# A change to a kernel

A Trainium2 kernel in raw Bass. Each change is traced through the code before it is run; then its result is given, and at the end why.

## The inputs

From the reference program:

~~~python
D_MODEL = 1024
BATCH = 1
SEQ = 512
DEPTH = 1
D_MIX = D_MODEL
EPS = 1e-6
GLA_HEADS = 4
GLA_DK = D_MODEL // 32
GLA_DV = D_MODEL // 16
GLA_QK = GLA_HEADS * GLA_DK
GLA_W = GLA_HEADS * GLA_DV
GLA_RANK = 16
GLA_TAU = 16.0
GLA_CHUNK = 64
FNET_GROUPS = 4
FNET_DG = D_MODEL // 16
FNET_W = FNET_GROUPS * FNET_DG
MLA_HEADS = 8
MLA_NOPE = D_MODEL // 16
MLA_ROPE = D_MODEL // 32
MLA_V = D_MODEL // 16
MLA_Q_RANK = D_MODEL // 4
MLA_KV_RANK = D_MODEL // 8
MLA_W = MLA_HEADS * MLA_V
ROPE_THETA = 10000.0
Q_BLOCK = 128
IN_SPLITS = (GLA_QK, GLA_QK, GLA_W, GLA_W, GLA_RANK, GLA_RANK, FNET_W, MLA_Q_RANK, MLA_KV_RANK, MLA_ROPE)
IN_WIDTH = GLA_QK * 2 + GLA_W * 2 + GLA_RANK * 2 + FNET_W + MLA_Q_RANK + MLA_KV_RANK + MLA_ROPE
N_GROUPS = 4
EXPERTS_PER_GROUP = 8
N_EXPERTS = N_GROUPS * EXPERTS_PER_GROUP
TOP_K = 2
D_EXPERT = D_MODEL // 4
kernel_name = "hybrid_gla_fnet_mla_hmoe_encoder"
~~~

The reference program's inputs, by name, type and shape:

~~~text
x: float32 [1, 512, 1024]
positions: int32 [1, 512]
norm1_g: float32 [1, 1024]
w_in: float32 [1, 1024, 1472]
gla_wa_f: float32 [1, 16, 128]
gla_ba_f: float32 [1, 128]
gla_wa_b: float32 [1, 16, 128]
gla_ba_b: float32 [1, 128]
gla_norm_g: float32 [1, 64]
fnet_w: float32 [1, 4, 64, 64]
mla_q_norm_g: float32 [1, 256]
mla_w_uq: float32 [1, 256, 768]
mla_kv_norm_g: float32 [1, 128]
mla_w_ukv: float32 [1, 128, 1024]
w_out: float32 [1, 1024, 1024]
norm2_g: float32 [1, 1024]
moe_w_rg: float32 [1, 1024, 4]
moe_b_rg: float32 [1, 4]
moe_w_re: float32 [1, 1024, 32]
moe_b_re: float32 [1, 32]
moe_w_gate: float32 [1, 32, 1024, 256]
moe_w_up: float32 [1, 32, 1024, 256]
moe_w_down: float32 [1, 32, 256, 1024]
final_norm_g: float32 [1024]
~~~

## The kernel

This version passes the check below. Parts that the changes do not touch are left out, as marked.

~~~python
from contextlib import ExitStack
import numpy as np
import concourse.bass as bass
from concourse import mybir
F32 = mybir.dt.float32
I32 = mybir.dt.int32
ALU = mybir.AluOpType
ACT = mybir.ActivationFunctionType
AX = mybir.AxisListType.X
P = 128
D = 1024
S = 512
T = S // P
C = D // P
EPS = 1e-6
GQ, GK, GV, GG, GA, FU, CQ, CKV, KR, W_IN = 0, 128, 256, 512, 768, 800, 1056, 1312, 1440, 1472
# ... lines 17 to 35 left out
def psum_plan():
    plan, fills, frees = {}, [0] * 8, [0] * 8
    def use(key, bank, readers=1, fill=1):
        fills[bank] += fill
        before = frees[bank]
        frees[bank] += readers
        plan[key] = (bank, fills[bank], before, frees[bank])
    turn = [0]
# ... lines 44 to 57 stand in the diff
            ring(("z", 1))
    for t in range(T):
        ring(("vg", t))
    ring("ckvT")
    for c in range(2):
        ring(("cqT", c))
    for d in range(2):
        ring(("kendT", d))
    for h in range(0, MH, 2):
        ring(("kT", h), readers=2)
    for d in range(2):
        ring(("kv", d, 0))
        ring(("kv", d, 1))
    for t in range(T):
        ring(("V", t))
    ring("krT")
    for t in range(T):
        ring(("qr", t))
        if t % 2:
            for h in range(GH):
                ring(("att", t // 2, h))
    for h in range(0, MH, 2):
        ring(("qn", h), readers=2)
# ... lines 81 to 171 left out
def encoder_kernel(nc, d, out):
    ctx = ExitStack()
    with ctx:
        def sb(name, shape, dt=F32):
            return ctx.enter_context(nc.sbuf_tensor(name, shape, dt))
        def sem(name):
            return ctx.enter_context(nc.semaphore(name))
        PLAN, FILLS, FREES = psum_plan()
        x_v = d["x"].rearrange("b (t p) n -> p (b t) n", p=P)
        out_v = out.rearrange("b (t p) n -> p (b t) n", p=P)
        w_in_v = d["w_in"][0].rearrange("(p c) n -> p c n", c=C)
# ... lines 183 to 186 left out
        x2_d = nc.dram_tensor("x_scratch", (S, D), F32, kind="Internal").ap()
        list_d = nc.dram_tensor("list_scratch", (NE * S, 2), F32, kind="Internal").ap()
        y_d = nc.dram_tensor("y_scratch", (2 * S, D), F32, kind="Internal").ap()
        y_rows = y_d.rearrange("t (h n) -> (t h) n", h=2)
        X = sb("X", [P, T, D])
        MIX = sb("MIX", [P, T, D])
        XT = sb("XT", [P, C * S])
        WO = sb("WO", [P, C * D])
        EW = sb("EW", [P, RING, 3, C * DE])
        G = sb("G", [P, 5632])
        ident = sb("ident", [P, P])
# ... lines 198 to 204 left out
        gain1 = sb("gain1", [P, C])
# ... lines 206 to 231 left out
        xnT = view(XT, 0, (C, S))
# ... lines 233 to 241 left out
        w_out_sb = view(WO, 0, (C, D))
        ew01 = EW[:, 0:2].rearrange("p r w n -> p (r w n)")
        ew23 = EW[:, 2:4].rearrange("p r w n -> p (r w n)")
        w_in_sb = view(ew01, 0, (C, W_IN))
# ... lines 246 to 254 left out
        ckr = view(ew23, 4096, (T, 160))
# ... lines 256 to 287 left out
        gfb = view(G, 4608, (D,))
        sqj = view(G, 3584, (D,))
# ... lines 290 to 298 left out
        xg = [X[:, 2, :], view(WO, 7168, (D,))]
        ovx = MIX[:, 0, :]
        yzero = MIX[:, 3, 512:D]
        onehot_held = [MIX[:, i, 0:512].rearrange("p (t d s) -> p t d s", t=T, d=2) for i in range(2)]
        diag_w1 = MIX[:, 1, 512:D].rearrange("p (t n) -> p t n", t=T)
# ... lines 304 to 309 left out
        dn_at = [EW[:, s, 2] for s in range(RING)] + [WO[:, 2 * C * DE:3 * C * DE], G[:, 0:C * DE],
                                                      X[:, 0:2, :].rearrange("p t n -> p (t n)")]
# ... lines 312 to 321 left out
        ov_s = sb("ov_s", [P, 1], I32)
        junk = MIX[:, 3, :]
        ywide = EW[:, :].rearrange("p r w n -> p (r w n)")
        ypair = view(ywide, 0, (T, 2, D))
        banks = [ctx.enter_context(nc.psum_tensor(f"bank{b}", [P, 512], F32)) for b in range(8)]
# ... lines 327 to 333 stand in the diff
        gate_w_landed = sem("gate_w_landed")
        mla_w_landed = sem("mla_w_landed")
        dft_landed = sem("dft_landed")
        folds_ready = sem("folds_ready")
        fnet_landed = sem("fnet_landed")
# ... lines 339 to 346 left out
        squares_ready = sem("squares_ready")
# ... lines 348 to 440 left out
        def open_bank(key):
            b, _, before, _ = PLAN[key]
            if before:
                nc.tensor.wait_ge(bank_free[b], before)
            return banks[b]
        def close_bank(ins, key):
            ins.then_inc(bank_full[PLAN[key][0]], 1)
        def filled(eng, key):
            b, full, _, _ = PLAN[key]
            eng.wait_ge(bank_full[b], full)
            return banks[b]
        def free_bank(ins, key):
            ins.then_inc(bank_free[PLAN[key][0]], 1)
        def drained(eng, key):
            b, _, _, after = PLAN[key]
            eng.wait_ge(bank_free[b], after)
        def spectrum(i):
            odd, blk, n = i // 2, i % 2, ODD if i // 2 else EVEN
            ps = banks[PLAN[("AB", i)][0]][:, 0:2 * n].rearrange("p (a k) -> p a k", a=2)
# ... lines 460 to 463 left out
        def linker(eng, chain):
            count = [0]
            def link(ins):
                count[0] += 1
                ins.then_inc(chain, 1)
# ... lines 469 to 471 left out
        block = ctx.enter_context(nc.Block())
        @block.sync
        def _(sp):
            sp.dma_start(posi[:, :],
                         d["positions"].rearrange("b (t p) -> p (b t)", p=P),
# ... lines 477 to 484 stand in the diff
                sp.dma_start(wa[g:g + 16, 0, :], d["gla_wa_f"][0]).then_inc(gate_w_landed, 16)
                sp.dma_start(wa[g + 16:g + 32, 1, :], d["gla_wa_b"][0]).then_inc(gate_w_landed, 16)
            for dst, src in ((ba[:, 0:1], d["gla_ba_f"].rearrange("l n -> n l")),
                             (ba[:, 1:2], d["gla_ba_b"].rearrange("l n -> n l")),
                             (gainq[:, :], d["mla_q_norm_g"][0].rearrange("(p c) -> p c", c=2)),
# ... lines 490 to 508 left out
            for b in range(2 * T):
                sp.dma_start(y_d[b * P:(b + 1) * P, :].rearrange("p (h n) -> p h n", h=2),
                             yzero.unsqueeze(1).to_broadcast([P, 2, 512])).then_inc(y_zeroed, 16)
# ... lines 512 to 549 left out
            for t in range(T):
# ... lines 551 to 559 left out
                sp.dma_start(x2_d[t * P:(t + 1) * P, :], X[:, t, :]).then_inc(x2_stored, 16)
# ... lines 561 to 593 left out
            for t in range(T - 1):
                sp.dma_start(X[:, t, :], x2_d[t * P:(t + 1) * P, :]).then_inc(x_back[t], 16)
# ... lines 596 to 619 left out
            for t in range(T - 1):
                sp.wait_ge(out_ready, t + 1)
                sp.dma_start(out_v[:, t, :], X[:, t, :]).then_inc(out_stored, 16)
            for n in range(2):
                sp.wait_ge(out_ready, T + n)
                cols = slice(n * 512, (n + 1) * 512)
                sp.dma_start(out_v[:, T - 1, cols], X[:, T - 1, cols]).then_inc(out_stored, 16)
            sp.wait_ge(out_stored, 16 * (T + 1))
# ... lines 628 to 641 stand in the diff
                    mm = pe.matmul(ps[0:width, :], w_in_sb[:, c, col:col + width], xnT[:, c, :],
                                   start=(c == 0), stop=(c == C - 1))
                close_bank(mm, key)
            def by_token(key, t, col, width):
                ps = open_bank(key)
                for c in range(C):
# ... lines 648 to 659 stand in the diff
            close_bank(pe.matmul(ps[:, :], ones, rdiag, start=True, stop=True), "R")
            by_feature(("pT", 2), GK, 128)
            pe.wait_ge(win_landed[0], 16)
            ps = open_bank(("pT", 0))
            for c in range(C):
                mm = pe.matmul(ps[32 * (c % 4):32 * (c % 4 + 1), :], w_in_sb[:, c, GA:GA + 32], xnT[:, c, :],
# ... lines 666 to 672 stand in the diff
                    drained(pe, ("pT", 0))
                    for dd in range(2):
                        ps = open_bank(("z", dd))
                        close_bank(pe.matmul(ps[:, :], wa[:, dd, :], gaT[:, :], start=True, stop=True), ("z", dd))
            pe.wait_ge(win_landed[2], 16)
            for t in range(T):
                by_token(("vg", t), t, GV, 512)
            pe.wait_ge(latents_ready, 8)
            ps = open_bank("ckvT")
            for t in range(T):
                mm = pe.transpose(ps[:, t * P:(t + 1) * P], ckr[:, t, 0:128], ident[:, :])
            close_bank(mm, "ckvT")
            for c in range(2):
                ps = open_bank(("cqT", c))
                for t in range(T):
                    mm = pe.transpose(ps[:, t * P:(t + 1) * P], ucq[:, t, 256 + c:512:2], ident[:, :])
                close_bank(mm, ("cqT", c))
            pe.wait_ge(gla_ready, 6)
            for dd in range(2):
                ps = open_bank(("kendT", dd))
                for t in range(T):
                    mm = pe.transpose(ps[:, t * P:(t + 1) * P], gexp[:, dd, 0, t * P:(t + 1) * P], ident[:, :])
                close_bank(mm, ("kendT", dd))
            drained(pe, "ckvT")
            pe.wait_ge(mla_w_landed, 32)
            for h in range(0, MH, 2):
                ps = open_bank(("kT", h))
                for u in range(2):
                    mm = pe.matmul(ps[NOPE * u:NOPE * (u + 1), :], w_ukv[:, h + u, 0:NOPE], ckvT, start=True, stop=True)
                close_bank(mm, ("kT", h))
            for dd in range(2):
                drained(pe, ("kendT", dd))
                for odd in range(2):
                    ps = open_bank(("kv", dd, odd))
# ... lines 707 to 712 left out
                    close_bank(mm, ("kv", dd, odd))
            for t in range(T):
                ps = open_bank(("V", t))
                close_bank(pe.matmul(ps[:, :], ckvT[:, t * P:(t + 1) * P], w_ukv[:, :, NOPE:],
                                     start=True, stop=True), ("V", t))
            pe.wait_ge(kr_rot, 1)
            ps = open_bank("krT")
            for t in range(T):
                mm = pe.transpose(ps[0:QD, t * P:(t + 1) * P], krp[:, t, :], ident[:, :])
            close_bank(mm, "krT")
            def within_chunks(dd):
                for h in range(GH):
                    open_bank(("att", dd, h))
                for t in range(T):
                    at = slice(t * P, (t + 1) * P)
                    for h in range(GH):
                        rows = slice(GDK * h, GDK * (h + 1))
                        mm = pe.matmul(banks[PLAN[("att", dd, h)][0]][:, at], kinv[rows, dd, at], qdec[rows, dd, at],
                                       start=True, stop=True)
                        if t == T - 1:
                            close_bank(mm, ("att", dd, h))
            drained(pe, ("cqT", 0))
            drained(pe, ("cqT", 1))
            for t in range(T):
                ps = open_bank(("qr", t))
# ... lines 738 to 740 left out
                close_bank(mm, ("qr", t))
                if t % 2:
                    within_chunks(t // 2)
            for h in range(0, MH, 2):
                ps = open_bank(("qn", h))
# ... lines 746 to 750 left out
                close_bank(mm, ("qn", h))
            pe.wait_ge(fnet_landed, 80)
            ps = open_bank("M")
# ... lines 754 to 757 left out
            close_bank(mm, "M")
# ... lines 759 to 763 left out
            for h in range(GH):
                ps = open_bank(("o", h))
# ... lines 766 to 768 left out
            def transpose_rope(half):
                ps = open_bank(("qrT", half))
                for t in range(T):
                    mm = pe.transpose(ps[:, t * P:(t + 1) * P],
                                      qr[:, t, 4 * half:4 * half + 4, :].rearrange("p h w -> p (h w)"), ident[:, :])
                close_bank(mm, ("qrT", half))
# ... lines 775 to 777 left out
            for dd in range(2):
                for n in range(1, NCH) if dd == 0 else range(NCH - 1):
                    t, u = n // 2, n % 2
                    for h in range(GH):
                        rows = slice(GDK * h, GDK * (h + 1))
                        mm = pe.matmul(banks[PLAN[("o", h)][0]][CHUNK * u:CHUNK * (u + 1), t * GDV:(t + 1) * GDV],
                                       qdec[rows, dd, n * CHUNK:(n + 1) * CHUNK], state[rows, dd, n, :],
                                       start=False, stop=False, skip_group_check=True)
                        if (dd, n) == (1, NCH - 2):
                            close_bank(mm, ("o", h))
            pe.wait_ge(dft_landed, 16)
            pe.wait_ge(folds_ready, 2)
            for i in range(4):
                ps = open_bank(("AB", i))
# ... lines 792 to 796 left out
                close_bank(mm, ("AB", i))
            def scores(i):
                ps = open_bank(("S", i))
                tq, h = attention_item(i)[0:2]
                close_bank(pe.matmul(ps[:, :], qT[0:QD, h, tq * P:(tq + 1) * P], kT[0:QD, h, :],
# ... lines 802 to 814 left out
            for t in range(T):
                ps = open_bank(("fy", t))
# ... lines 817 to 820 left out
                close_bank(mm, ("fy", t))
            for t in range(T):
                drained(pe, ("V", t))
            def out_part(t, n, first, last):
                ps = open_bank(("out", t, n)) if first == 0 else banks[PLAN[("out", t, n)][0]]
                for c in range(first, last):
                    mm = pe.matmul(ps[:, :], xnT[:, c, t * P:(t + 1) * P], w_out_sb[:, c, n * 512:(n + 1) * 512],
# ... lines 828 to 830 left out
                if last == C:
                    close_bank(mm, ("out", t, n))
# ... lines 833 to 877 left out
            for step in OUT_ORDER:
# ... lines 879 to 905 left out
                elif kind == "pick":
# ... lines 907 to 913 left out
                    if t == 0 and n == 1:
                        pe.wait_ge(squares_ready, SQ2 + 2 * T)
# ... lines 916 to 958 left out
            def transpose_h(par):
                return pe.transpose(banks[6 + par][:, 0:P], hg[:, par], ident[:, :])
            def down(place, par):
                bank = banks[4 + par]
# ... lines 963 to 973 left out
            def expert(e):
# ... lines 975 to 998 left out
                if e == 2:
                    pe.wait_ge(list_loaded, 32)
                    pe.wait_ge(hg_ready, 2)
                    ps = open_bank("listT")
                    pe.transpose(ps[:, 0:NE], lst[:, 0::2], ident[0:NE, 0:NE])
                    close_bank(pe.transpose(ps[:, NE:2 * NE], lst[:, 1::2], ident[0:NE, 0:NE]), "listT")
# ... lines 1005 to 1023 left out
                if e == NE - 3:
                    pe.wait_ge(xe_ready, NE - 1)
                    pe.wait_ge(onehot_ready, 2 * T)
                    for i in range(2):
                        for t in range(T):
                            mm = pe.transpose(banks[i][:, t * P:(t + 1) * P],
                                              onehot_held[i][:, t].rearrange("p d s -> p (d s)"), ident[:, :])
# ... lines 1031 to 1033 left out
            def last_x(n):
                pe.matmul(banks[sum_bank(T - 1)[n]][:, :], ident[:, :], X[:, T - 1, n * 512:(n + 1) * 512],
                          start=True, stop=False)
            def held_rows(t, i, start, last=False):
                for n in range(2):
                    rows = slice(BLOCK * n, BLOCK * (n + 1))
                    mm = pe.matmul(banks[sum_bank(t)[n]][:, :], slots_held[i][rows, t * P:(t + 1) * P], Y[rows, i],
# ... lines 1041 to 1059 left out
            with pe.If(pe.value_load(nmax[0:1, 0:1]) > BLOCK):
                pe.wait_ge(y_ready, NE)
                pe.nop().then_inc(ov_y, 1)
                with pe.Fori(0, NE * OVB) as n:
                    pe.wait_ge(ov_sc, n + 1)
                    for c in range(C):
                        mm = pe.transpose(banks[c // 4][:, c % 4 * P:(c % 4 + 1) * P], ovx[:, c:D:C], ident[:, :])
# ... lines 1067 to 1079 left out
            def rank_rows(t, r, weight, n, last=True):
                pe.wait_ge(pair_landed[t][r], 16)
                return pe.matmul(banks[sum_bank(t)[n]][:, :], weight, ypair[:, t, r, n * 512:(n + 1) * 512],
# ... lines 1083 to 1100 left out
        def _(act):
            link = linker(act, act_chain)
            norms = [0]
            act.dma_start(ident[:, :], d["c_ident"]).then_inc(ident_landed, 16)
            act.dma_start(small[:, :], d["c_small"]).then_inc(first_landed, 16)
            act.dma_start(gain1[:, :], d["norm1_g"][0].rearrange("(p c) -> p c", c=C)).then_inc(first_landed, 16)
            def root_guess(dst, src):
                norms[0] += 1
                act.wait_ge(var_ready, norms[0])
                link(act.activation(dst, src, ACT.Ln))
                act.activation(dst, dst, ACT.Exp, scale=-0.5).then_inc(guess_ready, 1)
            act.preload_act_table_set("natural_log_exp_and_others")
            def square_x(t):
# ... lines 1114 to 1127 stand in the diff
            act.activation(ropet[:, 0], ropet[:, 0], ACT.Sin).then_inc(tables_ready, 1)
            act.activation(ropet[:, 1], ropet[:, 1], ACT.Sin).then_inc(tables_ready, 1)
            act.preload_act_table_set("natural_log_exp_and_others")
            def copy_ckr(t):
                ps = filled(act, ("ckr", t))
# ... lines 1133 to 1156 stand in the diff
                free_bank(act.activation(vg[:, t, :], ps[:, :], ACT.Copy, scale=stat[:, 8 + t:9 + t]), ("vg", t))
            for t in range(T):
                drained(act, ("vg", t))
            ps = filled(act, "ckvT")
            act.wait_ge(consts_landed, 16 * N_CONSTS)
            free_bank(act.activation(ckvT, ps[:, :], ACT.Copy, scale=gainkv[:, 0:1]), "ckvT")
            for h in range(0, MH, 2):
                ps = filled(act, ("kT", h))
                free_bank(act.activation(kT[0:NOPE, h, :], ps[0:NOPE, :], ACT.Copy), ("kT", h))
            for t in range(0, T, 2):
                ps = filled(act, ("V", t))
                free_bank(act.activation(V[:, t, :], ps[:, :], ACT.Copy), ("V", t))
            ps = filled(act, "krT")
            free_bank(act.activation(kT[NOPE:QD, 0, :], ps[NOPE:QD, :], ACT.Copy), "krT")
            for t in range(T):
                ps = filled(act, ("qr", t))
                free_bank(act.activation(qr[:, t].rearrange("p h w -> p (h w)"), ps[:, 0:MH * ROPE],
                                         ACT.Copy, scale=float(QD) ** -0.5), ("qr", t))
# ... lines 1175 to 1178 left out
            for h in range(0, MH, 2):
                ps = filled(act, ("qn", h))
                free_bank(act.activation(qT[0:NOPE, h, :], ps[0:NOPE, :], ACT.Copy, scale=float(QD) ** -0.5), ("qn", h))
            ps = filled(act, "M")
            act.activation(fM[:, 0:2].rearrange("p a b n -> p (a b n)"), ps[:, :], ACT.Copy)
            free_bank(act.activation(fM[:, 2].rearrange("p b n -> p (b n)"), ps[:, 2 * P:], ACT.Copy, scale=-1.0), "M")
            for h in range(0, MH, 2):
                ps = filled(act, ("qrT", h // 4))
                rows = slice(ROPE * (h % 4), ROPE * (h % 4 + 1))
                free_bank(act.activation(qT[NOPE:QD, h, :], ps[rows, :], ACT.Copy), ("qrT", h // 4))
            for h in range(GH):
                ps = filled(act, ("o", h))
                act.activation(osq[:, h], ps[:, 0:T * GDV], ACT.Square).then_inc(squares_ready, 1)
            root_guess(rgla[:, 1], rgla[:, 0])
            for i in (0, 2):
                filled(act, ("AB", i))
                low, ps, high, mirrored = spectrum(i)
                act.activation(high, mirrored, ACT.Copy)
                free_bank(act.activation(low, ps, ACT.Copy), ("AB", i))
            def copy_fy(t):
                ps = filled(act, ("fy", t))
                free_bank(act.activation(MIX[:, t, 256:512], ps[:, 0:256], ACT.Copy), ("fy", t))
            def exponent(i):
                ps = filled(act, ("S", i))
                act.wait_ge(neg_max, i + 1)
                if i >= 4:
                    act.wait_ge(bank_full[PLAN[("PT", i - 4)][0]], PLAN[("PT", i - 4)][1])
# ... lines 1206 to 1211 left out
            for i in range(T * MH + 3):
                if EARLY <= i < T * MH:
                    exponent(i)
                if i == MIX_TURN:
                    for c in range(0, 4, 2):
                        ps = filled(act, ("mT", c))
                        free_bank(act.activation(xnT[:, c, :], ps[:, :], ACT.Copy), ("mT", c))
                j = i - 3
                if j >= 0:
# ... lines 1221 to 1224 left out
                    free_bank(act.activation(probsT[:, g, u, :, tile * P:(tile + 1) * P],
                                             ps[:, :].rearrange("p (k n) -> p k n", k=T), ACT.Copy), ("PT", j))
            for step in SIDE_ORDER:
                kind, t = step[0:2]
                if kind == "out":
                    n = step[2]
                    drained(act, step)
                    act.activation(banks[1][:, :], X[:, t, n * 512:(n + 1) * 512], ACT.Square,
                                   scale=float(D) ** -0.5, accum_out=rn2[:, t, 4 * n:4 * n + 1]).then_inc(squares_ready, 1)
                    act.wait_ge(squares_ready, SQ2 + 2 * t + n + 1)
                elif kind == "norm":
                    root_guess(rn2[:, t, 2:3], rn2[:, t, 1:2])
                elif kind == "T":
                    for q in range(2):
                        ps = filled(act, ("x2T", t, q))
                        free_bank(act.activation(xnT[:, 4 * q:4 * q + 4, t * P:(t + 1) * P],
                                                 ps[:, :].rearrange("p (c n) -> p c n", c=4), ACT.Copy), ("x2T", t, q))
                elif kind == "Lf":
                    ps = filled(act, step)
                    if t >= 2:
                        act.wait_ge(bank_full[PLAN[("L", t - 2)][0]], PLAN[("L", t - 2)][1])
                    else:
                        act.wait_ge(list_filled, 32)
                    free_bank(act.activation(lf[t % 2], ps[:, 0:P], ACT.Copy), step)
# ... lines 1249 to 1257 left out
            act.activation(xg[0][:, 512:D], banks[1][:, :], ACT.Copy).then_inc(picked, 1)
            def copy_half(half):
                for j in range(4):
                    c = 4 * half + j
                    ins = act.activation(xeT[:, c], banks[half][:, j * P:(j + 1) * P], ACT.Copy, scale=gain2[:, c:c + 1])
                return ins
            act.wait_ge(xe_full, 2)
            copy_half(1).then_inc(xe_ready, 1)
            def expert(e):
# ... lines 1267 to 1269 left out
                act.activation(hs[:, e % 2], banks[2 + e % 2][:, 0:P], ACT.Silu).then_inc(silu_done, 1)
# ... lines 1271 to 1273 left out
            for e in range(NE):
                expert(e)
                if e == 0:
                    act.wait_ge(weights_ready, 1)
                    act.wait_ge(scattered, 16 * 2 * T)
                    for i in range(2):
# ... lines 1280 to 1282 left out
                        act.dma_start(lst[i * PAIRS:(i + 1) * PAIRS, :].rearrange("p (a n) -> p a n", a=2),
                                      first.unsqueeze(1).to_broadcast([PAIRS, 2, 2 * BLOCK])).then_inc(list_loaded, 16)
                if e % 2 == 1 and e < NE - 2:
                    copy_tokens((e + 1) // 2)
                if e == NE - 3:
                    for i in range(2):
                        act.wait_ge(slots_full, i + 1)
                        act.activation(slots_held[i], banks[i][:, :], ACT.Copy).then_inc(slots_ready, 1)
            act.wait_ge(nmax_ready, 1)
            with act.If(act.value_load(nmax[0:1, 0:1]) > BLOCK):
                act.wait_ge(y_ready, NE)
                with act.Fori(0, NE * OVB) as n:
# ... lines 1295 to 1298 left out
                    act.activation(hs[:, 0], banks[2][:, 0:P], ACT.Silu).then_inc(ov_silu, 1)
            act.preload_act_table_set("natural_log_exp_and_others")
            def square_sum(n):
                act.wait_ge(sum_full, T + n)
                act.activation(sqj[:, 0:512], banks[sum_bank(T - 1)[n]][:, :], ACT.Square,
                               accum_out=stat[:, 48 + T - 1:48 + T] if n == 0 else tail_sq).then_inc(squares_ready, 1)
                act.wait_ge(squares_ready, SQ3 + T + n)
            for t in range(T - 1):
                act.wait_ge(x3_ready, 2 * t + 2)
                act.activation(sqj, X[:, t, :], ACT.Square, accum_out=stat[:, 48 + t:49 + t]).then_inc(squares_ready, 1)
                act.wait_ge(squares_ready, SQ3 + t + 1)
# ... lines 1310 to 1315 left out
        def _(dve):
            link = linker(dve, dve_chain)
            norms = [0]
            def variance(dst, ss, n):
                dve.tensor_scalar(dst, ss, 1.0 / n, EPS, ALU.mult, ALU.add).then_inc(var_ready, 1)
                norms[0] += 1
            def refine(guess, var, tmp, count=None):
                dve.wait_ge(guess_ready, count or norms[0])
# ... lines 1324 to 1330 stand in the diff
            link(dve.tensor_copy(posf[:, :], posi[:, :]))
            link(dve.tensor_tensor(ang, posf[:, :].unsqueeze(2).to_broadcast([P, T, HALF]),
                                   small[:, 49:65].unsqueeze(1).to_broadcast([P, T, HALF]), ALU.mult))
            link(dve.tensor_scalar(kk, ang, float(1.0 / (2.0 * np.pi)), MAGIC, ALU.mult, ALU.add))
            link(dve.tensor_scalar(kk, kk, MAGIC, None, ALU.subtract))
            for part in TWO_PI_PARTS:
                link(dve.scalar_tensor_tensor(ang, kk, -part, ang, ALU.mult, ALU.add))
# ... lines 1338 to 1346 stand in the diff
            refine(stat[:, 8:12], stat[:, 4:8], stat[:, 12:16])
            for t in range(T):
                dve.tensor_scalar(rdiag[:, t * P:(t + 1) * P], ident[:, :], stat[:, 8 + t:9 + t], None,
                                  ALU.mult).then_inc(rstd_ready, 1)
            ps = filled(dve, "R")
            free_bank(dve.tensor_copy(rrow, ps[:, :]), "R")
            drained(dve, "R")
            ps = filled(dve, ("pT", 1))
            free_bank(dve.scalar_tensor_tensor(qg, ps[:, :], float(GDK) ** -0.5, rrow, ALU.mult, ALU.mult), ("pT", 1))
            ps = filled(dve, ("pT", 2))
            free_bank(dve.tensor_tensor(kg, ps[:, :], rrow, ALU.mult), ("pT", 2))
            ps = filled(dve, ("pT", 0))
            free_bank(dve.tensor_tensor(gaT[:, :], ps[:, :], rrow, ALU.mult), ("pT", 0))
# ... lines 1360 to 1370 left out
            for dd in range(2):
# ... lines 1372 to 1377 left out
                else:
                    link(dve.tensor_copy(tot[:, dd], ends))
                    link(dve.tensor_tensor(la[:, dd], la[:, dd], cum[:, dd], ALU.subtract))
                    dve.tensor_tensor(cum[:, dd].rearrange("p (n s) -> p n s", s=CHUNK),
                                      la[:, dd].rearrange("p (n s) -> p n s", s=CHUNK),
                                      tot[:, dd].unsqueeze(2).to_broadcast([P, NCH, CHUNK]), ALU.add).then_inc(decay_sum, 1)
            copy_ucq(1)
            for dd in range(2):
                dve.wait_ge(decay_exp, 3 * dd + 3)
                if dd == 0:
                    drained(dve, ("pT", 1))
                    drained(dve, ("pT", 2))
# ... lines 1390 to 1392 left out
                dve.tensor_tensor(gexp[:, dd, 0].rearrange("p (n s) -> p n s", s=CHUNK),
                                  kinv[:, dd].rearrange("p (n s) -> p n s", s=CHUNK),
                                  dec[:, dd].unsqueeze(2).to_broadcast([P, NCH, CHUNK]), ALU.mult).then_inc(gla_ready, 1)
            copy_ucq(2)
            copy_ucq(3)
            dve.wait_ge(squares_ready, T + 8)
# ... lines 1399 to 1402 left out
            for t in range(T):
# ... lines 1404 to 1406 left out
                dve.tensor_scalar(ckr[:, t, 0:128], ckr[:, t, 0:128], stat[:, 36 + t:37 + t], None,
# ... lines 1408 to 1420 left out
            for dd in range(2):
                ps = [filled(dve, ("kv", dd, odd)) for odd in range(2)]
                order = range(NCH - 1) if dd == 0 else range(NCH - 1, 0, -1)
                for i, n in enumerate(order):
                    to = n + 1 if dd == 0 else n - 1
                    kv = ps[n % 2][:, n // 2 * GDV:(n // 2 + 1) * GDV]
                    if i == 0:
                        ins = dve.tensor_copy(state[:, dd, to, :], kv)
                    else:
                        ins = dve.scalar_tensor_tensor(state[:, dd, to, :], state[:, dd, n, :], dec[:, dd, n:n + 1], kv,
                                                       ALU.mult, ALU.add)
                    if i < NCH - 3:
                        link(ins)
                    else:
                        free_bank(ins, ("kv", dd, n % 2))
# ... lines 1436 to 1440 left out
            for dd in range(2):
                for h in range(GH):
# ... lines 1443 to 1445 left out
                    free_bank(dve.copy_predicated(att[:, :, h, :], mask[:, dd, :].unsqueeze(1).to_broadcast([P, T, P]),
# ... lines 1447 to 1451 left out
            for t in range(T):
                dve.tensor_tensor(vg[:, t, 256:512].rearrange("p (h v) -> p h v", h=GH),
                                  sgt[:, t].rearrange("p (h v) -> p h v", h=GH),
                                  gain_gla[:, :].unsqueeze(1).to_broadcast([P, GH, GDV]), ALU.mult).then_inc(gate_ready, 1)
# ... lines 1456 to 1459 left out
            for h in range(GH):
                dve.wait_ge(squares_ready, T + 8 + h + 1)
# ... lines 1462 to 1472 left out
            for h in range(GH):
                ps = filled(dve, ("o", h))
                free_bank(dve.tensor_tensor(MIX[:, :, h * GDV:(h + 1) * GDV],
                                            ps[:, 0:T * GDV].rearrange("p (t v) -> p t v", t=T),
                                            rgla[:, 1, h * T:(h + 1) * T].unsqueeze(2).to_broadcast([P, T, GDV]),
# ... lines 1478 to 1490 left out
            for i in range(T * MH + 6):
# ... lines 1492 to 1495 left out
                if i == MIX_TURN:
                    for c in range(1, 4, 2):
                        ps = filled(dve, ("mT", c))
                        free_bank(dve.tensor_copy(xnT[:, c, :], ps[:, :]), ("mT", c))
                tq = (i - 13) // MH
                if i >= 13 and (i - 13) % MH == 0:
                    ps = banks[PLAN[("O", tq)][0]]
                    dve.wait_ge(av_done, 2 * tq + 2)
                    free_bank(dve.tensor_copy(xnT[:, 4 + tq, :], ps[:, :]), ("O", tq))
# ... lines 1505 to 1518 left out
            for step in SIDE_ORDER:
# ... lines 1520 to 1525 left out
                elif kind == "norm":
                    drained(dve, ("out", t, 0))
                    drained(dve, ("out", t, 1))
                    dve.wait_ge(squares_ready, SQ2 + 2 * t + 2)
# ... lines 1530 to 1533 left out
                    dve.tensor_copy(lrow[:, t, :, 1], rn2[:, t, 2:3].to_broadcast([P, 2])).then_inc(row_ready, 1)
# ... lines 1535 to 1576 left out
            dve.tensor_copy(xg[0][:, 0:512], banks[0][:, :]).then_inc(picked, 1)
            held_w = nm[:, 0:4 * T].rearrange("p (t e r) -> p t e r", e=2, r=2)
            for pair in (1, 2):
# ... lines 1580 to 1584 left out
                if pair == 1:
# ... lines 1586 to 1588 left out
                    dve.tensor_tensor(held_w, oh[:, :, :, NE - 2:NE].rearrange("p t r e -> p t e r"),
                                      wts[:, :, :].unsqueeze(2).to_broadcast([P, T, 2, 2]), ALU.mult).then_inc(weights_ready, 1)
# ... lines 1591 to 1599 left out
            def gated(e):
# ... lines 1601 to 1603 left out
                dve.tensor_tensor(hg[:, e % 2], hs[:, e % 2], banks[2 + e % 2][:, P:2 * P], ALU.mult).then_inc(hg_ready, 1)
            def copy_h(e):
# ... lines 1606 to 1608 left out
                dve.tensor_copy(hT[:, e % 2].rearrange("p m s -> p (m s)"), banks[6 + e % 2][:, 0:P]).then_inc(hT_ready, 1)
            def copy_y(e):
# ... lines 1611 to 1613 left out
                dve.tensor_copy(Y[:, e % 2], banks[4 + e % 2][:, :]).then_inc(y_ready, 1)
# ... lines 1615 to 1637 left out
            def diagonals():
                for t in range(1, T):
                    dve.tensor_scalar(diag_w1[:, t], ident[:, :], wts[:, t, 1:2], None, ALU.mult).then_inc(diag_ready, 1)
                dve.tensor_scalar(diag_w0, ident[:, :], wts[:, T - 1, 0:1], None, ALU.mult).then_inc(diag_ready, 1)
# ... lines 1642 to 1666 left out
            with dve.If(dve.value_load(nmax[0:1, 0:1]) > BLOCK):
                with dve.Fori(0, NE * OVB) as n:
# ... lines 1669 to 1676 left out
                    dve.tensor_tensor(hg[:, 0], hs[:, 0], banks[2][:, P:2 * P], ALU.mult).then_inc(ov_hg, 1)
                    dve.wait_ge(ov_hT, n + 1)
                    dve.tensor_copy(hT[:, 0].rearrange("p m s -> p (m s)"), banks[6][:, 0:P]).then_inc(ov_hc, 1)
                    dve.wait_ge(ov_y, n + 2)
                    dve.tensor_copy(Y[:, 0], banks[4][:, :]).then_inc(ov_yc, 1)
            def mean_square(t):
                dve.wait_ge(squares_ready, SQ3 + t + 1)
# ... lines 1684 to 1700 left out
            def add_sum(t, n):
# ... lines 1702 to 1704 left out
                dve.tensor_tensor(half, banks[sum_bank(t)[n]][:, :], half, ALU.add).then_inc(x3_ready, 1)
# ... lines 1706 to 1730 left out
            dve.wait_ge(squares_ready, SQ3 + T + 1)
# ... lines 1732 to 1741 left out
        def _(pool):
# ... lines 1743 to 1754 left out
            pool.wait_ge(squares_ready, T)
# ... lines 1756 to 1771 left out
            for t in range(T):
                drained(pool, ("ckr", t))
# ... lines 1774 to 1858 left out
~~~

## The check

Each version is built for the chip and then run in the instruction-level simulator with its race detector on. The run must end, and the outputs must be finite and agree with the reference within bounds. A version can fail by a data race, a semaphore race, a deadlock, NaN or inf, wrong values, a read of memory that it has not written, or a refusal by the build. The simulator fills memory that was never written with NaN and refuses most reads of bytes that still belong to an earlier tile.

## Change 1, to the kernel above

~~~diff
--- before.py
+++ after.py
@@ -44,14 +44,16 @@
     def ring(key, readers=1):
         use(key, turn[0] % 8, readers)
         turn[0] += 1
-    for c in range(C):
-        ring(("xT", c))
+    for t in range(T):
+        for q in range(2):
+            ring(("xT", t, q))
+    for t in range(T):
+        ring(("ckr", t))
     ring(("pT", 1))
     ring("R")
     ring(("pT", 2))
     ring(("pT", 0))
     for t in range(T):
-        ring(("ckr", t))
         ring(("ucq", t))
         if t == 0:
             ring(("z", 0))
@@ -327,7 +329,7 @@
         bank_full = [sem(f"bank_full{b}") for b in range(8)]
         bank_free = [sem(f"bank_free{b}") for b in range(8)]
         x_landed = [sem(f"x_landed{t}") for t in range(T)]
-        win_landed = [sem(f"win_landed{i}") for i in range(3)]
+        win_landed = [sem(f"win_landed{i}") for i in range(4)]
         first_landed = sem("first_landed")
         ident_landed = sem("ident_landed")
         consts_landed = sem("consts_landed")
@@ -477,8 +479,10 @@
                          allow_slow_non_contiguous=True).then_inc(first_landed, 16)
             for t in range(T):
                 sp.dma_start(X[:, t, :], x_v[:, t, :]).then_inc(x_landed[t], 16)
+                if t == 0:
+                    sp.dma_start(w_in_sb[:, :, CKV:W_IN], w_in_v[:, :, CKV:W_IN]).then_inc(win_landed[3], 16)
             sp.dma_start(w_in_sb[:, :, GQ:GV], w_in_v[:, :, GQ:GV]).then_inc(win_landed[1], 16)
-            sp.dma_start(w_in_sb[:, :, GA:W_IN], w_in_v[:, :, GA:W_IN]).then_inc(win_landed[0], 16)
+            sp.dma_start(w_in_sb[:, :, GA:CKV], w_in_v[:, :, GA:CKV]).then_inc(win_landed[0], 16)
             sp.dma_start(w_in_sb[:, :, GV:GA], w_in_v[:, :, GV:GA]).then_inc(win_landed[2], 16)
             sp.wait_ge(gatew_zero, 2)
             for g in range(0, P, 32):
@@ -628,14 +632,13 @@
         @block.tensor
         def _(pe):
             pe.wait_ge(ident_landed, 16)
-            for t in range(T):
+            def transpose_x(t):
                 pe.wait_ge(x_landed[t], 16)
-                for c in range(C):
-                    if t == 0:
-                        open_bank(("xT", c))
-                    mm = pe.transpose(banks[PLAN[("xT", c)][0]][:, t * P:(t + 1) * P], X[:, t, c:D:C], ident[:, :])
-                    if t == T - 1:
-                        close_bank(mm, ("xT", c))
+                for q in range(2):
+                    ps = open_bank(("xT", t, q))
+                    for j in range(4):
+                        mm = pe.transpose(ps[:, j * P:(j + 1) * P], X[:, t, 4 * q + j:D:C], ident[:, :])
+                    close_bank(mm, ("xT", t, q))
             def by_feature(key, col, width):
                 ps = open_bank(key)
                 for c in range(C):
@@ -648,12 +651,21 @@
                     mm = pe.matmul(ps[:, 0:width], xnT[:, c, t * P:(t + 1) * P], w_in_sb[:, c, col:col + width],
                                    start=(c == 0), stop=(c == C - 1))
                 close_bank(mm, key)
+            def key_latent(t):
+                for q in range(2):
+                    drained(pe, ("xT", t, q))
+                by_token(("ckr", t), t, CKV, 160)
+            transpose_x(0)
+            pe.wait_ge(win_landed[3], 16)
+            key_latent(0)
+            transpose_x(1)
+            transpose_x(2)
+            key_latent(1)
+            transpose_x(3)
+            key_latent(2)
+            key_latent(3)
             pe.wait_ge(win_landed[1], 16)
-            ps = open_bank(("pT", 1))
-            for c in range(C):
-                drained(pe, ("xT", c))
-                mm = pe.matmul(ps[:, :], w_in_sb[:, c, GQ:GQ + 128], xnT[:, c, :], start=(c == 0), stop=(c == C - 1))
-            close_bank(mm, ("pT", 1))
+            by_feature(("pT", 1), GQ, 128)
             pe.wait_ge(ones_ready, 1)
             pe.wait_ge(rstd_ready, T)
             ps = open_bank("R")
@@ -666,7 +678,6 @@
                                start=(c < 4), stop=(c >= 4))
             close_bank(mm, ("pT", 0))
             for t in range(T):
-                by_token(("ckr", t), t, CKV, 160)
                 by_token(("ucq", t), t, FU, 512)
                 if t == 0:
                     pe.wait_ge(gate_w_landed, 16 * 8)
@@ -1114,14 +1125,21 @@
                 act.wait_ge(x_landed[t], 16)
                 act.activation(junk, X[:, t, :], ACT.Square, accum_out=stat[:, t:t + 1]).then_inc(squares_ready, 1)
                 act.wait_ge(squares_ready, t + 1)
+            def copy_x(t):
+                ps = filled(act, ("xT", t, 1))
+                for j in range(4):
+                    ins = act.activation(xnT[:, 4 + j, t * P:(t + 1) * P], ps[:, j * P:(j + 1) * P], ACT.Copy,
+                                         scale=gain1[:, 4 + j:5 + j])
+                free_bank(ins, ("xT", t, 1))
             square_x(0)
+            act.wait_ge(first_landed, 48)
+            copy_x(0)
             square_x(1)
-            act.wait_ge(first_landed, 48)
-            for c in range(0, C, 2):
-                ps = filled(act, ("xT", c))
-                free_bank(act.activation(xnT[:, c, :], ps[:, :], ACT.Copy, scale=gain1[:, c:c + 1]), ("xT", c))
             square_x(2)
+            copy_x(1)
+            copy_x(2)
             square_x(3)
+            copy_x(3)
             root_guess(stat[:, 8:12], stat[:, 4:8])
             act.preload_act_table_set("silu_and_others")
             act.wait_ge(angles_ready, 1)
@@ -1133,24 +1151,27 @@
                 free_bank(act.activation(ckr[:, t, :], ps[:, 0:160], ACT.Copy, scale=stat[:, 8 + t:9 + t]), ("ckr", t))
                 drained(act, ("ckr", t))
                 act.activation(squares_out[:, 0:128], ckr[:, t, 0:128], ACT.Square, accum_out=stat[:, 20 + t:21 + t]).then_inc(squares_ready, 1)
-                act.wait_ge(squares_ready, T + 2 * t + 1)
+                act.wait_ge(squares_ready, T + t + 1)
+            def square_cq(t):
                 drained(act, ("ucq", t))
                 act.activation(squares_out, ucq[:, t, 256:512], ACT.Square, accum_out=stat[:, 16 + t:17 + t]).then_inc(squares_ready, 1)
-                act.wait_ge(squares_ready, T + 2 * t + 2)
+                act.wait_ge(squares_ready, 2 * T + t + 1)
             act.wait_ge(rstd_ready, T)
-            copy_ckr(0)
+            for t in range(T):
+                copy_ckr(t)
+            square_cq(0)
             for dd in range(2):
                 act.wait_ge(gate_abs, dd + 1)
                 link(act.activation(gexp[:, dd, 0], gexp[:, dd, 0], ACT.Exp))
                 act.activation(gexp[:, dd, 1], gexp[:, dd, 0], ACT.Ln, bias=1.0).then_inc(gate_log, 1)
-            copy_ckr(1)
+            square_cq(1)
             for dd in range(2):
                 act.wait_ge(decay_sum, dd + 1)
                 act.activation(gexp[:, dd, 0], cum[:, dd], ACT.Exp, scale=1.0 / TAU).then_inc(decay_exp, 1)
                 act.activation(gexp[:, dd, 1], cum[:, dd], ACT.Exp, scale=-1.0 / TAU).then_inc(decay_exp, 1)
                 act.activation(dec[:, dd], tot[:, dd], ACT.Exp, scale=1.0 / TAU).then_inc(decay_exp, 1)
-            copy_ckr(2)
-            copy_ckr(3)
+            square_cq(2)
+            square_cq(3)
             root_guess(stat[:, 32:40], stat[:, 24:32])
             for t in range(T):
                 ps = filled(act, ("vg", t))
@@ -1324,7 +1345,12 @@
                 link(dve.tensor_tensor(tmp, guess, guess, ALU.mult))
                 link(dve.scalar_tensor_tensor(tmp, tmp, -0.5, var, ALU.mult, ALU.mult))
                 link(dve.scalar_tensor_tensor(guess, tmp, 1.5, guess, ALU.add, ALU.mult))
+            def copy_x(t):
+                ps = filled(dve, ("xT", t, 0))
+                free_bank(dve.tensor_tensor(xnT[:, 0:4, t * P:(t + 1) * P], ps[:, :].rearrange("p (c n) -> p c n", c=4),
+                                            gain1[:, 0:4].unsqueeze(2).to_broadcast([P, 4, P]), ALU.mult), ("xT", t, 0))
             dve.wait_ge(first_landed, 48)
+            copy_x(0)
             dve.tensor_copy(lrow[:, :, :, 0], small[:, 41:49].rearrange("p (t r) -> p t r", t=T)).then_inc(row_ready, 1)
             ang = ropet[:, 0]
             kk = ropet[:, 1]
@@ -1338,9 +1364,8 @@
             link(dve.tensor_scalar(ang, ang, 3.1415925, -3.1415925, ALU.min, ALU.max))
             link(dve.scalar_tensor_tensor(kk, ang, -1.0, ang, ALU.mult, ALU.min))
             dve.tensor_scalar(kk, kk, float(np.pi / 2), None, ALU.add).then_inc(angles_ready, 1)
-            for c in range(1, C, 2):
-                ps = filled(dve, ("xT", c))
-                free_bank(dve.tensor_scalar(xnT[:, c, :], ps[:, :], gain1[:, c:c + 1], None, ALU.mult), ("xT", c))
+            for t in range(1, T):
+                copy_x(t)
             dve.wait_ge(squares_ready, T)
             variance(stat[:, 4:8], stat[:, 0:4], D)
             dve.wait_ge(var_ready, norms[0])
~~~

### Trace

1. The diff, hunk by hunk.
 - `psum_plan`: eight keys `("xT", t, q)` replace `("xT", c)`, and the four `("ckr", t)` move ahead of `("pT", 1)`.
 - `win_landed` grows from 3 to 4.
 - SP: the DMA of `GA:W_IN` is split into `GA:CKV` (index 0) and `CKV:W_IN` (index 3, issued after x tile 0).
 - PE: `transpose_x(t)` fills two banks per token tile, `key_latent(t)` runs the ckr matmuls early, and ("pT", 1) goes through `by_feature`.
 - PE: ckr is removed from the ucq loop.
 - ACT: `copy_x(t)` evacuates q=1, interleaved with the squares.
 - ACT: `copy_ckr` is split, with `square_cq` taking the ucq part and new `squares_ready` constants.
 - DVE: `copy_x(t)` evacuates q=0, tile 0 before the angle work and tiles 1 to 3 after it.

2. Bank numbers, with `turn % 8`. xT(0,0) to xT(3,1) take banks 0 to 7 and ckr 0 to 3 take banks 0 to 3. pT1=4, R=5, pT2=6, pT0=7, ucq0=0, z0=1, z1=2, ucq1=3, ucq2=4, ucq3=5. That makes 22 keys, so vg0 is bank 6. The old plan had 8+4+4+4+2 = 22 as well, so every later key keeps its bank.

3. Does the PE fill each bank in plan order? PE order is x(0), ckr0, x(1), x(2), ckr1, x(3), ckr2, ckr3, pT1, R, pT2, pT0, ucq0, z0, z1, ucq1 to ucq3, vg. Bank 0 gets xT(0,0), ckr0, ucq0, vg2. Bank 1 gets xT(0,1), ckr1, z0, vg3. Bank 2 gets xT(1,0), ckr2, z1. Bank 3 gets xT(1,1), ckr3, ucq1. Bank 4 gets xT(2,0), pT1, ucq2. Bank 7 gets xT(3,1), pT0, vg1. Across banks the plan lists xT(3,·) before ckr0 while the PE does ckr0 first, but the counts are per bank and these banks differ, so `bank_full` values agree.

4. Can the PE overwrite a bank still being read? ckr0 opens bank 0 with `before` = 1, met by DVE's `free_bank` on xT(0,0). ckr3 opens bank 3 with 1, met by ACT's copy_x(1). pT1 opens bank 4 with 1, from DVE copy_x(2). ucq0 opens bank 0 with 2, from ACT copy_ckr(0). z0 waits for 2 on bank 1, from copy_ckr(1). Each access pair is separated by a count, so no bank collision arises.

5. ACT `copy_x` issues four activations and only the last increments `bank_free`. Is that enough? The Trainium skill's PSUM page calls the ScalarE queue strict FIFO, and all four precede the increment on one engine. Their outputs are the disjoint rows `xnT[:, 4 + j, ...]`, read by the PE only after `drained(pe, ("xT", t, q))`. The engine's own order and the one count cover them.

6. Indices. The transpose reads `X[:, t, 4 * q + j:D:C]`, so c = 4q+j, with stride 8 and 128 elements, as `c:D:C` had before. q=0 slot j goes to `xnT[:, 0:4]` by DVE with gain1 columns 0 to 3. q=1 goes to rows 4 to 7 with `gain1[:, 4 + j:5 + j]`. At t=3 the columns are 384:512. The mapping is whole.

7. Operand legality. The DVE `tensor_tensor` has a PSUM input [128,4,128], an SBUF input gain1 broadcast with step 0 to the same shape, and an SBUF output. The PSUM page allows one PSUM tensor input to VectorE, and only one is used. Four transposes in one bank do not accumulate onto each other, and the same page accepts that packing. gain1 is covered by `first_landed` 48: posi, small and gain1 at 16 each, waited by both engines before copy_x(0).

8. Weights. ckr reads columns 1312:1472, the slice landed under `win_landed[3]`, waited before `key_latent(0)`. pT0 reads 768:800 and ucq reads 800:1312, both inside `GA:CKV`, after `win_landed[0]`. pT1 reads GQ after `win_landed[1]`. Each semaphore has one DMA of 16, so the full count means landed.

9. Deadlock at the start? DVE: copy_x(0), angles, copy_x(1..3), then squares_ready T. ACT: square 0, copy 0, square 1, square 2, copy 1, copy 2, square 3, copy 3, then `root_guess`, which waits on DVE's variance. PE: ckr1 waits on DVE copy_x(1), which follows an angle chain depending only on landed inputs. x(3) follows ckr1, and ACT reaches square 3 after copy 2, which needs only x(2). DVE's copy 3 needs x(3). No edge returns, since DVE waits on ACT only after its copies, and ACT's copies wait on no DVE work except through the PE counts just followed.

10. Deadlock in the middle? ACT copies all four ckr after `rstd_ready` T. The PE filled them before waiting for rstd itself, so `filled` is met without ACT progress. square_cq(0) waits for ucq0 drained, in the position where the old copy_ckr(0) waited for it; square_cq(1), (2) and (3) likewise keep their places around the gate work. ucq1 needs bank 3 at 2, from copy_ckr(3), which no longer waits on gates. So ACT gains no new wait on DVE.

11. `squares_ready` values. After the x squares: 4. copy_ckr(t) adds one and waits T+t+1: 5, 6, 7, 8. square_cq(t) waits 2T+t+1: 9, 10, 11, 12. DVE waits T+8 = 12, and the next waits T+8+h+1 are unchanged. `squares_out` is rewritten only after each such wait. ACT is the only engine printed as incrementing it here.

12. Readers of ckr. Pool waits `drained(pool, ("ckr", t))`, with values 2 on banks 0 to 3, so it follows the ACT copy. DVE rescales ckr after 12, past every ACT read of it.

13. Early writes. ckr, at `view(ew23, 4096, (T, 160))`, and `squares_out` are now written after `rstd_ready` but possibly while the PE still reads `rdiag` for R and DVE still reads `rrow`. Formerly ckr0 was filled after pT0, hence after R. Would any of these share bytes? The views of `rdiag`, `rrow` and `squares_out` are in omitted lines, as is what Pool writes from ckr. No printed line shows an overlap, so this remains a doubt and not a finding.

14. Weighing. Bank plan, counts, indices, weight slices and the squares constants all agree, and no wait cycle appears. The riskiest new access is the PE writing ckr0 into bank 0 after DVE's read of xT(0,0). It is closed by `open_bank` waiting `bank_free[0]` at 1, and by `drained(pe, ("xT", t, q))` for the xnT read. The remaining risk is an alias race with the earlier ckr writes, which the printed lines cannot show. The forecast is a pass.

Verdict before the run: it passes the check (chance of passing: 79 in 100).

### Result

The version passed the check. It also gave the right result on a Trainium2 chip.

## Why change 1 passed

A near version deadlocked:

~~~text
DeadlockException: Deadlock detected!
simulate(): machine quiescent with 51 timeline(s) still parked — deadlock:
  core 0 I-2937: parked on SemWait { wait: SyncWait { sync_type: semaphore, id: 145, ant_name: Some("gate_abs"), wait_mode: sem_ge_imm, wait_value: Some(1), wait_reg: None }, receive_overhead_ns: 8 }
  core 0 I-3671: parked on SemWait { wait: SyncWait { sync_type: semaphore, id: 101, ant_name: Some("bank_full1"), wait_mode: sem_ge_imm, wait_value: Some(3), wait_reg: None }, receive_overhead_ns: 7 }
[cut]
~~~

From that version to this one:

~~~diff
--- before.py
+++ after.py
@@ -1152,15 +1152,18 @@
                 drained(act, ("ckr", t))
                 act.activation(squares_out[:, 0:128], ckr[:, t, 0:128], ACT.Square, accum_out=stat[:, 20 + t:21 + t]).then_inc(squares_ready, 1)
-                act.wait_ge(squares_ready, T + 2 * t + 1)
+                act.wait_ge(squares_ready, T + t + 1)
+            def square_cq(t):
                 drained(act, ("ucq", t))
                 act.activation(squares_out, ucq[:, t, 256:512], ACT.Square, accum_out=stat[:, 16 + t:17 + t]).then_inc(squares_ready, 1)
-                act.wait_ge(squares_ready, T + 2 * t + 2)
+                act.wait_ge(squares_ready, 2 * T + t + 1)
             act.wait_ge(rstd_ready, T)
-            copy_ckr(0)
+            for t in range(T):
+                copy_ckr(t)
+            square_cq(0)
             for dd in range(2):
                 act.wait_ge(gate_abs, dd + 1)
                 link(act.activation(gexp[:, dd, 0], gexp[:, dd, 0], ACT.Exp))
                 act.activation(gexp[:, dd, 1], gexp[:, dd, 0], ACT.Ln, bias=1.0).then_inc(gate_log, 1)
-            copy_ckr(1)
+            square_cq(1)
             for dd in range(2):
                 act.wait_ge(decay_sum, dd + 1)
@@ -1168,6 +1171,6 @@
                 act.activation(gexp[:, dd, 1], cum[:, dd], ACT.Exp, scale=-1.0 / TAU).then_inc(decay_exp, 1)
                 act.activation(dec[:, dd], tot[:, dd], ACT.Exp, scale=1.0 / TAU).then_inc(decay_exp, 1)
-            copy_ckr(2)
-            copy_ckr(3)
+            square_cq(2)
+            square_cq(3)
             root_guess(stat[:, 32:40], stat[:, 24:32])
             for t in range(T):
~~~

The place most likely to break is the wait between the key latents and the gates. The new plan puts the four `("ckr", t)` fills on banks 0 to 3 ahead of the gate fills, so `z0` is the third fill of bank 1. PE's `open_bank` for it waits for `bank_free[1]` at 2, and the second free there comes from `copy_ckr(1)`. ACT must therefore copy that latent before it waits on `gate_abs`.

In the passing version `for t in range(T): copy_ckr(t)` stands before the `gate_abs` loop. All four banks are freed with nothing from the gates needed.

The near version ran only `copy_ckr(0)` first. ACT then parks at `gate_abs` 1, as the message shows. The other printed wait is `bank_full1` at 3, which is the fill of `z0`; likely it is the evacuator of `z0` that waits there. PE's own wait is cut from the message, and the `gate_abs` increment is in left-out lines.

`copy_ckr(2)` and `copy_ckr(3)` stood later still, although `z1` on bank 2 and `ucq1` on bank 3 need their frees. Bringing only `copy_ckr(1)` forward was not run. The deciding rule, that a bank refills only after its earlier reader frees it, comes from the code.

The trace in hindsight. Steps 4 and 10 carry the result. Step 4 has "z0 waits for 2 on bank 1, from copy_ckr(1)", and step 10 notes that the copies precede the gates. Step 10 names only `ucq1` on bank 3, however; it never joins the `z0` wait to ACT's `gate_abs` wait, which is the cycle of the near run. Step 14 names bank 0 as the riskiest access, and that is not where the near version stopped.

The counts recheck: 22 keys, `vg0` on bank 6, squares 5 to 8 and then 9 to 12. 

Step 13 rested on left-out view lines. The passing run reports no race there, which settles that doubt for the simulator's check.

To carry over. When fills are moved earlier in a shared bank rotation, check for each following fill of the same bank that the engine freeing it does so before its own wait on whatever that fill leads to.
